# A change to a kernel

A Trainium2 kernel in raw Bass. Each change is traced through the code before it is run; then its result is given, and at the end why.

## The inputs

From the reference program:

~~~python
D_MODEL = 1024
BATCH = 1
SEQ = 512
DEPTH = 1
CONV_W = D_MODEL // 2
N_HEADS = 8
HEAD_DIM = (D_MODEL - CONV_W) // N_HEADS
ATTN_W = N_HEADS * HEAD_DIM
IN_COLS = 3 * CONV_W + 3 * ATTN_W
CONV_K = 3
D_FF = 2816
PLE_DIM = 256
DILATED_PAIRS = ((128, 1), (512, 4), (2048, 16))
BLOCK = 128
EPS = 1e-6
MIX_WIDTH = D_MODEL
A_HEADS = 4
A_DV = MIX_WIDTH // 2 // A_HEADS
A_DK = A_DV // 2
B_HEADS = 4
B_DV = MIX_WIDTH // 2 // B_HEADS
B_DK = B_DV // 2
A_QK = A_HEADS * A_DK
A_V = A_HEADS * A_DV
B_QK = B_HEADS * B_DK
B_V = B_HEADS * B_DV
GLA_RANK = 16
GLA_GATE_TEMP = 16.0
CONV_W_2 = 3
CHUNK = 64
IN_WIDTHS = (2 * A_QK, A_V, A_V, 4 * A_HEADS, B_QK, B_QK, B_V, B_V, 2 * GLA_RANK)
IN_COLS_2 = 2 * A_QK + A_V + A_V + 4 * A_HEADS + B_QK + B_QK + B_V + B_V + 2 * GLA_RANK
_drawn_inputs = setup_inputs
def setup_inputs(seed=0):
    out = dict(first_inputs(seed))
    for name, value in second_inputs(seed + 1).items():
        if name != "x":
            out[name + "_2"] = value
    return out
def setup_inputs(seed=0):
    import zlib
    import numpy as np
    out = dict(_drawn_inputs(seed))
    spreads = {}
    factors = {'conv_b': 7.12,
     'ffn_conv_b': 8.0,
     'g_ple': 6.096,
     'mlstm_conv_b_2': 4.954,
     'mlstm_norm_2': 3.201,
     'gla_b_2': 34.865,
     'ffn_conv_b_2': 6.084,
     'gla_norm_2': 5.644}
    for name, (base, spread) in spreads.items():
        noise = np.random.default_rng([zlib.crc32(name.encode()), seed]).standard_normal(out[name].shape)
        drawn = base * np.exp(spread * noise) if base else spread * noise
        out[name] = __import__('jax').numpy.asarray(drawn.astype(out[name].dtype))
    for name, factor in factors.items():
        out[name] = (out[name] * factor).astype(out[name].dtype)
    return out
~~~

## The kernel

This version passes the check below. Parts that the changes do not touch are left out, as marked.

~~~python
from contextlib import ExitStack
import concourse.bass as bass
from concourse import mybir
F32 = mybir.dt.float32
F32R = mybir.dt.float32r
ALU = mybir.AluOpType
ACT = mybir.ActivationFunctionType
P = 128
T = 512
NT = T // P
D = 1024
DK = D // P
DFF = 2816
FC = DFF // P
CW = 512
CK = CW // P
H1 = 8
HD = 64
H2 = 4
DV = 128
UW = 8 * P
NS = 4
# ... lines 23 to 37 left out
NPRM = _param_columns()
class Stage:
    def __init__(self, sem, base):
        self.sem = sem
        self.base = base
UNITS = {}
def _unit_table():
# ... lines 45 to 51 stand in the diff
    return at
NU = _unit_table()
DOWN_TILES = (6, 6, 5, 5)
def tokens(j, n=1):
    return slice(j * P, (j + n) * P)
def build(nc, dram, out, stop=None):
    ctx = ExitStack()
    with ctx:
        base = [(nc.sbuf_base + 63) // 64 * 64]
        def put(name, shape, dt, at=None):
            size = 4
            for s in shape[1:]:
                size *= s
            if at is None:
                at = base[0]
                base[0] += (size + 31) // 32 * 32
            return nc.alloc_sbuf_tensor_at(name, shape, dt, offset=at)
        KB = 1024
        X = put("X", [P, DK, T], F32)
# ... lines 71 to 73 left out
        A_at = base[0]
# ... lines 75 to 77 left out
        WH = put("WH", [P, NS, UW], F32R)
        WL = put("WL", [P, NS, UW], F32R)
        TMP_at = base[0]
        TMP = put("TMP", [P, 4, T], F32)
# ... lines 82 to 84 left out
        RS = put("RS", [P, T], F32)
        PRM = put("PRM", [P, NPRM], F32)
        CST = put("CST", [P, 3, P], F32)
        COL = put("COL", [P, 256], F32)
        assert base[0] <= nc.sbuf_usable_end, (base[0], nc.sbuf_usable_end)
        IDENT, INVD, BONE = (CST[:, i, :] for i in range(3))
        YH = put("YH", [P, DK, T], F32R, S_at)
        YL = put("YL", [P, DK, T], F32R, S_at + 16 * KB)
# ... lines 93 to 100 left out
        RC = COL[:, 252:256]
# ... lines 102 to 108 left out
        GH = put("GH", [P, DK, T], F32R, S_at)
        GL = put("GL", [P, DK, T], F32R, S_at + 16 * KB)
        R = S_at + 32 * KB
        VB = put("VB", [P, NT, CW], F32, R)
        YB = put("YB", [P, H2, T], F32, R + 8 * KB)
        AO = put("AO", [P, NT, CW], F32, R + 16 * KB)
        Q2 = put("Q2", [P, 2, T], F32, R + 24 * KB)
        K2 = put("K2", [P, 2, T], F32, R + 28 * KB)
        XG = put("XG", [P, 2, T], F32, R + 32 * KB)
        SA = put("SA", [P, 2, T], F32, R + 36 * KB)
        QB = put("QB", [P, 2, T], F32, R + 40 * KB)
        KB_ = put("KB", [P, 2, T], F32, R + 44 * KB)
        LM = put("LM", [P, 8 * P], F32, R + 48 * KB)
        AK = put("AK", [P, 2, T], F32, R + 52 * KB)
# ... lines 123 to 131 stand in the diff
        MIX = put("MIX", [P, DK, T], F32, S_at + 32 * KB)
        MIX2 = put("MIX2", [P, DK, T], F32, A_at)
        PS = ctx.enter_context(nc.psum_tensor("PS", [P, 8, T], F32))
        pb = [PS[:, i, :] for i in range(8)]
        def sem(name):
            return ctx.enter_context(nc.semaphore(name))
        def prm(name, i=0, rows=slice(0, P)):
            return PRM[rows, PCOLS[name] + i:PCOLS[name] + i + 1]
# ... lines 140 to 161 left out
        BSS, MSS, DN, NRM = COL[:, 128:144], COL[:, 144:160], COL[:, 164:172], COL[:, 172:204]
        CUM = (XG[:, 0, :], XG[:, 1, :], YB[:, 2, :], YB[:, 3, :])
        GATE = ((TMP[:, 2, :], TMP[:, 3, :]), (TMP[:, 0, :], TMP[:, 1, :]),
# ... lines 165 to 168 left out
        EPS_C, EPS64_C, ONE_C = prm("eps", 0), prm("eps", 1), prm("eps", 2)
        s_raw = [sem(f"s_raw{i}") for i in range(NS)]
        s_hi = sem("s_hi")
        s_split = sem("s_split")
        s_used = sem("s_used")
# ... lines 174 to 196 left out
        FS = {"ffn": {}, "ffn2": {}}
        for w in ("pad", "t1", "ta", "t3", "act", "up", "h", "sh", "sl"):
            s_chunk = sem(f"s_ffn_{w}")
            FS["ffn"][w], FS["ffn2"][w] = Stage(s_chunk, 0), Stage(s_chunk, FC)
        s_pin, s_ph, s_pl, s_pgt, s_sg, s_pm, s_ppj, s_pp = (
            sem(f"s_{w}") for w in ("pin", "ph", "pl", "pgt", "sg", "pm", "ppj", "pp"))
# ... lines 203 to 208 stand in the diff
        SBANK = (1, 6)
        PBANK = (2, 3, 7, 1)
        s_mix, s_mix2, s_bcc = sem("s_mix"), sem("s_mix2"), sem("s_bcc")
        (s_sel, s_row, s_rw8, s_gabs, s_stk, s_stt, s_cols, s_dup, s_kqf, s_gpr, s_lax, s_la, s_xg, s_lm) = (
            sem(f"s_{w}") for w in ("sel", "row", "rw8", "gabs", "stk", "stt", "cols", "dup", "kqf", "gpr", "lax",
                                      "la", "xg", "lm"))
        s_vb, s_aof, s_dd, s_ee, s_lv, s_gs, s_gb, s_sad, s_sao, s_go, s_oc, s_ybq = (
            sem(f"s_{w}") for w in ("vb", "aof", "dd", "ee", "lv", "gs", "gb", "sad", "sao", "go", "oc", "ybq"))
        s_apad, s_a1, s_a3, s_aqk, s_br, s_va, s_zero = (
            sem(f"s_{w}") for w in ("apad", "a1", "a3", "aqk", "br", "va", "zero"))
        s_bc, s_ms2, s_ad, s_w, s_sw, s_mo, s_hb, s_hf, s_hst, s_gn, s_y2, s_y2t, s_y2h, s_y2l = (
# ... lines 220 to 222 left out
        LIMIT = {"mixer1": UNITS["ffn"][0], "block1": UNITS["bva"][0]}.get(stop, NU)
# ... lines 224 to 237 left out
        def each_unit(eng, step, start=0, limit=LIMIT):
            for u0, iters, widths in runs(start, limit):
                n = len(widths)
                first = 1 if u0 == 0 or iters == 1 else 0
                if first:
                    for j in range(n):
                        step(u0, 0, n, j, widths[j])
                    if u0 == 0 and eng.engine == nc.sync.engine:
                        eng.dma_start(BT[:], dram["bias"]).then_inc(s_bt, 16)
                if iters > first:
                    with eng.Fori(first, iters) as i:
                        for j in range(n):
                            step(u0, i, n, j, widths[j])
        @block.sync
        def _(sp):
            for k in range(0, DK, 2):
                sp.dma_start(X[:, k:k + 2, :], dram["x"][:, k:k + 2, :]).then_inc(s_xin[k // 2], 16)
# ... lines 255 to 257 left out
            def load(u0, i, n, j, width):
                slot = (u0 + j) % NS
                wait(sp, s_split, i, n, u0 + j - NS + 1)
                if isinstance(i, int):
                    src = dram["w"][u0 + j + n * i, :, 0:width]
                else:
                    src = dram["w"][bass.ds(i * n + (u0 + j), 1), :, 0:width].rearrange("o p w -> p (o w)")
                sp.dma_start(RAW[:, slot, 0:width], src).then_inc(s_raw[slot], 16)
            each_unit(sp, load)
            last = {"mixer1": "ffn", "block1": "mix2"}.get(stop, "fpost")
            for k in range(DK):
                ge(sp, s_x[last], k + 1)
                sp.dma_start(out[:, k, :], X[:, k, :]).then_inc(s_out, 16)
            sp.wait_ge(s_out, 16 * DK)
        @block.gpsimd
        def _(pool):
            def split(u0, i, n, j, width):
                slot = (u0 + j) % NS
                wait(pool, s_used, i, n, u0 + j - NS + 1)
                wait(pool, s_raw[slot], i, 16 * n // NS, 16 * ((u0 + j) // NS + 1))
                nc.gpsimd.tensor_scalar(WH[:, slot, 0:width], RAW[:, slot, 0:width], 1.0, 1.0, ALU.mult, ALU.mult).then_inc(s_hi, 1)
                wait(pool, s_hi, i, n, u0 + j + 1)
                nc.gpsimd.tensor_tensor(WL[:, slot, 0:width], RAW[:, slot, 0:width],
                                        WH[:, slot, 0:width].bitcast(F32), ALU.subtract).then_inc(s_split, 1)
# ... lines 282 to 290 left out
            pool.wait_ge(s_used, UNITS["bva"][0])
# ... lines 292 to 294 left out
            def distance(h, l):
# ... lines 296 to 304 left out
                ref = x[:, :, b - 1:b].to_broadcast([P, T // (2 * b), 2 * b])
                nc.gpsimd.tensor_tensor(DIST[g % 3].rearrange("p (n w) -> p n w", w=2 * b), x, ref,
                                        ALU.subtract).then_inc(s_dd, 1)
            split_unit("ao", 0)
            split_unit("ao", 1)
            for l in range(NL):
                distance(0, l)
                if l == 2 or l == 5:
# ... lines 313 to 319 stand in the diff
                    split_unit(*u)
                for l in range(3, NL):
# ... lines 322 to 328 stand in the diff
                for m in tiles:
                    nc.gpsimd.tensor_tensor(mix[:, m, :], mix[:, m, :], RS[:], ALU.mult).then_inc(s_mn, 1)
            over_rms("post", MIX, s_mix, range(DK))
            each_unit(pool, split, UNITS["ffn2"][0] + NS, NU)
            over_rms("fpost", MIX2, s_mix2, range(OWN, DK))
        @block.tensor
        def _(pe):
            def mm3(o, lh, ll, rh, rl, start, stop):
                nc.tensor.matmul(o, lh, rh, start=start, stop=False)
                nc.tensor.matmul(o, lh, rl, start=False, stop=False)
                return nc.tensor.matmul(o, ll, rh, start=False, stop=stop)
            def ready(u):
                pe.wait_ge(s_split, u + 1)
            def col_tiles(u, slots, tiles, o, hi, lo, each=None, start=True, stop=True):
                s = u % NS
                for n, k in zip(slots, tiles):
                    if each is not None:
                        ge(pe, each, k + 1)
                    c = tokens(n)
                    ins = mm3(o, WH[:, s, c], WL[:, s, c], hi[:, k, :], lo[:, k, :],
                              start and n == slots[0], stop and n == slots[-1])
                return ins
            def col_unit(u, o, hi, lo, each=None):
                return col_tiles(u, range(DK), range(DK), o, hi, lo, each)
            def side_by_side(u0, banks, hi, lo, each, middle):
                for n in range(len(banks)):
                    ready(u0 + n)
                for k in range(DK):
                    ge(pe, each, k + 1)
                    for n, b in enumerate(banks):
# ... lines 359 to 361 left out
                        if k == DK - 1:
                            ins.then_inc(s_used, 1)
                            if n == 1:
                                middle()
            def row_unit(u, n, hi, lo, banks=4, each=None):
                s = u % NS
                if each is not None:
                    ge(pe, each, 2 * n + 2)
                for t in range(NT):
                    for kk in range(2):
                        k = 2 * n + kk
                        c = slice(kk * T, (kk + 1) * T)
                        ins = mm3(pb[banks + t], hi[:, k, tokens(t)], lo[:, k, tokens(t)], WH[:, s, c], WL[:, s, c],
                                  k == 0, k == DK - 1)
                return ins
# ... lines 377 to 385 left out
            u0 = UNITS["qk"][0]
# ... lines 387 to 470 left out
            def out_projection(name, each, free):
                for m in range(DK):
                    u = UNITS[name][0] + m
                    ready(u)
                    if m >= 2:
                        ge(pe, free, m - 1)
                    col_unit(u, pb[m % 2], YH, YL, each if m == 0 else None).then_inc(s_used, 1)
# ... lines 478 to 481 left out
            def ffn(f, norm, down, free):
                S, u0 = FS[f], UNITS[f][0]
# ... lines 484 to 497 left out
                u0 = UNITS[down][0]
# ... lines 499 to 572 left out
            for n in range(4):
                u = UNITS["ao"][0] + n
                ready(u)
                row_unit(u, n, GH, GL).then_inc(s_used, 1)
# ... lines 577 to 581 left out
            def level_step(h, j):
# ... lines 583 to 590 left out
                if n >= 2:
                    pe.wait_ge(s_sad, n - 1)
# ... lines 593 to 604 left out
            def mix_step(h, j):
                n = NT * h + j
                pe.wait_ge(s_sad, n + 1)
# ... lines 608 to 618 left out
            for h in range(H2):
                if h == 1:
                    pe.wait_ge(s_gr, H2)
                    key_query_units(1, 4)
                if h >= 2:
                    for m in range(2 * h - 4, 2 * h - 2):
                        u = UNITS["aqk"][0] + m
                        ready(u)
                        if m < 2:
                            pe.wait_ge(s_dup, 4)
                        else:
                            pe.wait_ge(s_apad, m - 1)
                        col_unit(u, pb[4 + m % 2], GH, GL).then_inc(s_used, 1)
                for j in range(NT + 1):
                    if j < NT:
# ... lines 634 to 649 stand in the diff
            def lstm_scores(n):
                h, j = divmod(n, NT)
                hp, ht = (h % 2) * HD, h // 2
                if j == 0:
                    if h == 0:
                        pe.wait_ge(s_zero, 32)
                        pe.wait_ge(s_sad, 4 * NT)
                        pe.wait_ge(s_sao, 4 * NT)
                    else:
                        pe.wait_ge(s_bcc, 2 * h)
# ... lines 660 to 664 left out
                if n == 0:
                    pe.wait_ge(s_aqk, 4)
                    pe.wait_ge(s_oc, H2)
                if n >= 2:
                    pe.wait_ge(s_sw, 2 * (n - 1))
                nc.tensor.matmul(pb[2 + n % 2], AK[hp:hp + HD, ht, tokens(j)], AQ[hp:hp + HD, ht, :],
                                 start=True, stop=True).then_inc(s_ms2, 1)
            def lstm_mix(n):
                h, j = divmod(n, NT)
# ... lines 674 to 680 stand in the diff
                    for i in tiles:
                        m = NT * d + i
                        first = j == (0 if d == 0 else i) and m % 3 == 0
# ... lines 684 to 704 stand in the diff
            statistic("fpost")
        @block.scalar
        def _(act):
            n_ac = [0]
            def link(ins):
                n_ac[0] += 1
                ins.then_inc(s_ac, 1)
                act.wait_ge(s_ac, n_ac[0])
            A = nc.scalar.activation
            def norm_tile(n, gain, i, per, j, hi, x=None, split=True):
                src = at(X, i, j, per) if x is None else x
                if split:
                    wait(act, s_x[n], i, per, j + 1)
                    A(at(hi, i, j, per), src, ACT.Copy, scale=prm_at(gain, 0, i, per, j)).then_inc(s_gh[n].sem, 1)
                wait(act, s_acc[n], i, per, j - 1)
                A(SQ[:, j % 2, :], src, ACT.Square).then_inc(s_sq[n].sem, 1)
            def norm_root(n, bank=6):
                ge(act, s_ms[n], 1)
                A(RS[:], pb[bank], ACT.Sqrt, bias=EPS_C).then_inc(s_sd[n].sem, 1)
            act.wait_ge(s_prm, 32)
            for k in range(DK):
                if k % 2 == 0:
                    act.wait_ge(s_xin[k // 2], 16)
                A(AH[:, k, :], X[:, k, :], ACT.Copy, scale=prm("g_mix", k)).then_inc(s_gh["mix"].sem, 1)
                if k >= 2:
                    ge(act, s_acc["mix"], k - 1)
                A(SQ[:, k % 2, :], X[:, k, :], ACT.Square).then_inc(s_sq["mix"].sem, 1)
            norm_root("mix")
            A(RC, pb[7][:, 0:NT], ACT.Sqrt, bias=EPS_C).then_inc(s_rcd, 1)
            def head_root(u):
                act.wait_ge(s_hms, u + 1)
                q = u < CK
                A(SC[:, u % 2, :], pb[2 + u % 2], ACT.Sqrt, bias=EPS64_C if q else EPS_C,
                  scale=1.0 if q else 1.0 / HD).then_inc(s_hsd, 1)
            for u in range(8):
# ... lines 740 to 742 left out
                A(TMP[:, 2 + u % 2, :], TMP[:, u % 2, :], ACT.Square).then_inc(s_zsq, 1)
# ... lines 744 to 750 left out
            act.wait_ge(s_used, UNITS["v"][0] + 4)
            for t in range(NT):
                A(V[:, t, :], pb[4 + t], ACT.Copy, scale=RC[:, t:t + 1]).then_inc(s_v, 1)
# ... lines 754 to 809 left out
            def ffn(f, norm, func, down):
                S = FS[f]
                norm_root(norm)
                def chunk(i, j):
                    wait(act, S["pad"], i, 2, j + 1)
                    wait(act, S["h"], i, 2, j - 1)
                    A(TMP[:, j, :], PAD[:, j, 0:T], ACT.Identity, bias=prm_at("fcb" + sfx, 0, i, 2, j),
                      scale=prm_at("fcw" + sfx, 0, i, 2, j)).then_inc(S["t1"].sem, 1)
# ... lines 818 to 827 left out
                u0 = UNITS[down][0]
# ... lines 829 to 893 left out
            def gate_exp(h):
                gate, log = GATE[h]
# ... lines 896 to 899 left out
                A(log, log, ACT.Exp, scale=-1.0).then_inc(s_gx, 1)
            def gate_log(h):
                act.wait_ge(s_gx, h + 1)
                A(GATE[h][1], GATE[h][1], ACT.Ln, bias=ONE_C).then_inc(s_lax, 1)
            gate_exp(0)
            gate_exp(1)
            A(ROW[2], ROW[2], ACT.Ln, bias=ONE_C[rows]).then_inc(s_rw8, 1)
# ... lines 907 to 909 left out
            act.wait_ge(s_used, UNITS["bvb"][0] + 2)
            for t in range(NT):
                A(VB[:, t, :], pb[4 + t], ACT.Copy, scale=RC[:, t:t + 1]).then_inc(s_vb, 1)
# ... lines 913 to 917 left out
            def decay_step(h, l):
# ... lines 919 to 922 left out
                A(d[:, :, 1, :], d[:, :, 1, :], ACT.Exp, scale=1.0 / 16.0).then_inc(s_ee, 1)
            def conv_pair(m):
                dst = (AQ if m < 2 else AK)[:, m % 2, :]
                act.wait_ge(s_apad, m + 1)
                A(dst, PAD[:, 0, 0:T], ACT.Identity, bias=prm("mcb", m), scale=prm("mcw", m)).then_inc(s_a1, 1)
                act.wait_ge(s_a3, m + 1)
                A(dst, dst, ACT.Silu).then_inc(s_aqk, 1)
            def head_out(h):
                act.wait_ge(s_go, NT * (h + 1))
                act.wait_ge(s_lv, NL * min(h + 1, H2))
                A(YB[:, h, :], pb[3], ACT.Copy).then_inc(s_oc, 1)
            for h in range(H2):
# ... lines 935 to 938 left out
                if h == 0:
                    gate_columns()
                    act.wait_ge(s_used, UNITS["ao"][0] + 4)
                    for t in range(NT):
                        A(AO[:, t, :], pb[4 + t], ACT.Sigmoid, scale=RC[:, t:t + 1]).then_inc(s_aof, 1)
# ... lines 944 to 946 left out
                for j in range(NT):
# ... lines 948 to 957 left out
                    if j == 3 and h < H2 - 1:
                        for l in range(3):
                            decay_step(h + 1, l)
                    act.wait_ge(s_gb, n + 1)
                    if n >= 2:
                        act.wait_ge(s_go, n - 1)
                    parts = [c for c in (slice(0, j * P), slice((j + 1) * P, T)) if c.stop > c.start]
                    for c in parts:
# ... lines 966 to 985 stand in the diff
                    if j == 0:
                        act.wait_ge(s_bc, h + 1)
                        act.wait_ge(s_ybq, 1)
                        if h:
                            act.wait_ge(s_ad, 2 * n)
                            act.wait_ge(s_w, 2 * n)
                        for d in range(2):
                            A(TMP[:, 2 + d, :], pb[d], ACT.Copy).then_inc(s_bcc, 1)
                        act.wait_ge(s_bcc, 2 * h + 2)
                    for d in range(2):
                        c = CG[:, j, d, h + H2 * d:h + H2 * d + 1]
                        act.wait_ge(s_ad, 2 * n + d + 1)
                        off = slice((j + 1) * P, T) if d == 0 else slice(0, j * P)
                        if off.stop > off.start:
                            A(WT[:, n % 2, d, off], TMP[:, 2 + d, off], ACT.Exp, bias=c)
# ... lines 1001 to 1023 stand in the diff
            norm_root("fpost")
        @block.vector
        def _(dve):
            V_ = nc.vector
            n_vc = [0]
            def link(ins):
                n_vc[0] += 1
                ins.then_inc(s_vc, 1)
                dve.wait_ge(s_vc, n_vc[0])
# ... lines 1033 to 1037 left out
            def add_square(n, i, per, j):
# ... lines 1039 to 1041 left out
                else:
                    wait(dve, s_acc[n], i, per, j)
                    V_.tensor_tensor(ACC[:], ACC[:], SQ[:, j % 2, :], ALU.add).then_inc(s_acc[n].sem, 1)
            def norm_reciprocal(n, columns=0):
                ge(dve, s_sd[n], 1)
                V_.reciprocal(RS[:], RS[:]).then_inc(s_rs[n].sem, 1)
                ge(dve, s_rs[n], 1)
                if columns:
                    dve.wait_ge(s_rcd, columns)
                    V_.reciprocal(RC, RC).then_inc(s_rc, 1)
# ... lines 1052 to 1058 left out
            def normed(u):
# ... lines 1060 to 1062 left out
                V_.scalar_tensor_tensor((QT if u < CK else KT)[:, u % CK, :], TMP[:, u % 2, :],
                                        prm("qg" if u < CK else "kg"), r, ALU.mult, ALU.mult).then_inc(s_qk, 1)
            for u in range(8):
                dve.wait_ge(s_used, gq + u + 1)
# ... lines 1067 to 1070 left out
                V_.tensor_tensor(TMP[:, u % 2, :], pb[u % 2], RS[:], ALU.mult).then_inc(s_z, 1)
# ... lines 1072 to 1074 left out
            def conv_c(j):
                dve.wait_ge(s_used, uc + 3 * j + 1)
                V_.tensor_tensor(TMP[:, 0, :], pb[(3 * j) % 2], RS[:], ALU.mult).then_inc(s_cuf, 1)
            def conv_x(j):
                dve.wait_ge(s_used, uc + 3 * j + 2)
                V_.tensor_tensor(TMP[:, 1, :], pb[(3 * j + 1) % 2], RS[:], ALU.mult).then_inc(s_cuf, 1)
                dve.wait_ge(s_cuf, 3 * j + 2)
                V_.tensor_tensor(PAD[:, 0, 2:T + 2], TMP[:, 0, :], TMP[:, 1, :], ALU.mult).then_inc(s_cx, 1)
            def conv_b(j):
# ... lines 1084 to 1087 left out
                dve.wait_ge(s_used, uc + 3 * j + 3)
                V_.tensor_tensor(t, t, pb[(3 * j + 2) % 2], ALU.mult).then_inc(s_cuf, 1)
                dve.wait_ge(s_cuf, 3 * j + 3)
                V_.tensor_tensor(YC[:, j, :], t, RS[:], ALU.mult).then_inc(s_yc, 1)
# ... lines 1092 to 1160 left out
            def ffn(f, norm, down):
                S, u0 = FS[f], UNITS[f][0]
# ... lines 1163 to 1196 left out
                u0 = UNITS[down][0]
# ... lines 1198 to 1255 left out
            V_.tensor_tensor(BRV, BRV, MB, ALU.add).then_inc(s_gabs, 1)
            def projected(pair, bank):
                for n in range(2):
                    dve.wait_ge(s_used, UNITS[f"kq{pair}"][0] + n + 1)
                    V_.tensor_tensor(KQ[pair][n], pb[bank + n], RS[:], ALU.mult).then_inc(s_dup, 1)
            def cumulated(h):
                dve.wait_ge(s_lax, h + 1)
                gate, L = GATE[h]
# ... lines 1264 to 1266 left out
                V_.tensor_tensor_scan(CUM[h][HD:P, 1:T], L[HD:P, 0:T - 1], L[HD:P, 0:T - 1], 0.0,
                                      ALU.add, ALU.min).then_inc(s_xg, 1)
# ... lines 1269 to 1288 left out
            def conv_tile(m):
                dve.wait_ge(s_used, UNITS["aqk"][0] + m + 1)
                if m:
                    dve.wait_ge(s_a3, m)
                V_.tensor_tensor(PAD[:, 0, 1:T + 1], pb[4 + m % 2], RS[:], ALU.mult).then_inc(s_apad, 1)
                dst = (AQ if m < 2 else AK)[:, m % 2, :]
                dve.wait_ge(s_apad, m + 1)
# ... lines 1296 to 1298 left out
                V_.scalar_tensor_tensor(dst, PAD[:, 0, 2:T + 2], prm("mcw", 8 + m), dst,
                                        ALU.mult, ALU.add).then_inc(s_a3, 1)
            masked = TMP[:, 0:2, :].rearrange("p a (l c) -> p (a l) c", c=P)
            for h in range(H2):
# ... lines 1303 to 1305 left out
                if h == 1:
                    cumulated(2)
                    cumulated(3)
                    dve.wait_ge(s_xg, H2)
# ... lines 1310 to 1313 left out
                for j in range(NT):
                    n = NT * h + j
                    dve.wait_ge(s_gs, n + 1)
                    if n >= 2:
                        dve.wait_ge(s_go, n - 1)
                    link(V_.tensor_tensor(masked, PS[:, SBANK[n % 2]:SBANK[n % 2] + 2, :].rearrange(
                                              "p a (l c) -> p (a l) c", c=P),
                                          LM.rearrange("p (l c) -> p l c", c=P), ALU.mult))
# ... lines 1322 to 1351 stand in the diff
                h, j = divmod(n, NT)
                if j == 0:
                    dve.wait_ge(s_bcc, 2 * h + 2)
                if n >= 2:
                    dve.wait_ge(s_mo, n - 1)
                for d in range(2):
                    c = CG[:, j, d, h + H2 * d:h + H2 * d + 1]
                    V_.scalar_tensor_tensor(WT[:, n % 2, d, tokens(j)], TMP[:, 2 + d, tokens(j)], c, NEG[:, d, :],
                                            ALU.add, ALU.add).then_inc(s_ad, 1)
            def weighted(n):
                j = n % NT
                dve.wait_ge(s_ms2, n + 1)
                for d in range(2):
                    dve.wait_ge(s_w, 2 * n + d + 1)
                    c = slice(j * P, T) if d == 0 else slice(0, (j + 1) * P)
                    w = WT[:, n % 2, d, c]
# ... lines 1368 to 1379 stand in the diff
                link(ins)
# ... lines 1381 to 1407 stand in the diff
            for m in range(DK):
                dve.wait_ge(s_mn, m + 1)
                V_.tensor_tensor(X[:, m, :], X[:, m, :], MIX[:, m, :], ALU.add).then_inc(s_x["ffn2"].sem, 1)
                if m:
                    low("ffn2", "fpre2", (m - 1) // 2, 2, (m - 1) % 2, AH, AL)
                    add_square("ffn2", (m - 1) // 2, 2, (m - 1) % 2)
            low("ffn2", "fpre2", 3, 2, 1, AH, AL)
            add_square("ffn2", 3, 2, 1)
            ffn("ffn2", "ffn2", "down2")
            norm_reciprocal("fpost")
            dve.wait_ge(s_mix2, DK)
            for m in range(DK):
# ... lines 1420 to 1423 left out
                V_.tensor_tensor(X[:, m, :], X[:, m, :], MIX2[:, m, :], ALU.add).then_inc(s_x["fpost"].sem, 1)
def _masks(np):
# ... lines 1426 to 1434 left out
    bias = (log[:, None] - slopes[None, :, None] * np.maximum(dist, 0)[:, None]).astype(np.float32)
# ... lines 1436 to 1446 left out
def _column_units(np, w):
    k, c = w.shape
    return w.reshape(k // P, P, c // P, P).transpose(2, 1, 0, 3).reshape(c // P, P, k)
def _row_units(np, w):
    return w.reshape(4, 2, P, T).transpose(0, 2, 1, 3).reshape(4, P, 2 * T)
# ... lines 1452 to 1460 left out
def _layout(np, a):
# ... lines 1462 to 1464 left out
    conv = np.stack([_column_units(np, x) for x in (cc, cx, cb)], axis=1).reshape(12, P, UW)
    gate_up = lambda x, y: np.stack([_column_units(np, x), _column_units(np, y)], axis=1).reshape(2 * FC, P, UW)
    proj = _column_units(np, g("w_ple_proj")).reshape(2, 4, P, 2 * P).transpose(0, 2, 1, 3).reshape(2, P, UW)
    o = np.cumsum([0, 512, 512, 512, 16, 256, 256, 512, 512, 32])
    aqk, av, ao, ag, bq, bk, bv, br, blr = (w2[:, o[i]:o[i + 1]] for i in range(9))
    small = np.zeros((D, P), w2.dtype)
    small[:, 0:4], small[:, 4:8] = ag[:, 0:4], ag[:, 8:12]
    small[:, 32:36], small[:, 36:40] = ag[:, 4:8], ag[:, 12:16]
    small[:, 64:96] = blr
    ubk, ubq, ubv = _column_units(np, bk), _column_units(np, bq), _row_units(np, bv)
    w = np.concatenate([
# ... lines 1476 to 1482 stand in the diff
        gw[16 * d:16 * d + 16, :, d] = g("gla_w2_2")[d].reshape(16, H2, HD)
    prm = np.zeros((P, NPRM), np.float32)
    def put(name, v, rows=slice(0, P)):
        prm[rows, PCOLS[name]:PCOLS[name] + v.shape[1]] = v
    cols = lambda v: v.reshape(-1, P).T
    taps = lambda v: np.concatenate([cols(x) for x in v], axis=1)
    put("eps", np.repeat(np.array([[EPS, HD * EPS, 1.0, 0.0]], np.float32), P, axis=0))
    for name, src in (("g_mix", "g_mix"), ("g_ffn", "g_ffn"), ("g_ple", "g_ple"), ("pre2", "norm_mix_pre_2"),
                      ("post2", "norm_mix_post_2"), ("fpre2", "norm_ffn_pre_2"), ("fpost2", "norm_ffn_post_2"),
                      ("g_oc", "g_out_conv"), ("g_oa", "g_out_attn"), ("cb", "conv_b"), ("mcb", "mlstm_conv_b_2"),
                      ("fcb", "ffn_conv_b"), ("fcb2", "ffn_conv_b_2"), ("mnorm", "mlstm_norm_2"),
                      ("gnorm", "gla_norm_2")):
        put(name, cols(g(src).reshape(-1)))
    for name, src in (("cw", "conv_w"), ("mcw", "mlstm_conv_w_2"), ("fcw", "ffn_conv_w"), ("fcw2", "ffn_conv_w_2")):
# ... lines 1497 to 1504 left out
def kernel(**inputs):
# ... lines 1506 to 1509 left out
    w, gw, prm = _layout(np, a)
    consts, bias, masks, sel, neg = _masks(np)
# ... lines 1512 to 1516 left out
    dram = {k: nc.dram_tensor(f"in_{k}", v.shape, F32, kind="ExternalInput").ap() for k, v in arrays.items()}
# ... lines 1518 to 1522 left out
~~~

## The check

Each version is built for the chip and then run in the instruction-level simulator with its race detector on. The run must end, and the outputs must be finite and agree with the reference within bounds. A version can fail by a data race, a semaphore race, a deadlock, NaN or inf, wrong values, a read of memory that it has not written, or a refusal by the build. The simulator fills memory that was never written with NaN and refuses most reads of bytes that still belong to an earlier tile. The race detector takes semaphore waits and drains, with what follows from them, as order. Queue order serves between TensorE's matmuls and transposes, except in the row-tile case below; on another engine it does not order a compute instruction's write after an earlier compute instruction's read, whatever the distance. It also counts as data races, when nothing orders them, two engines on one PSUM bank and 32-partition quadrant, reads included; two matmuls from different row tiles of one tiling mode into one bank and quadrant; and two Pool instructions in which different Q7 cores both read or both write the same 16 partitions, the cores being counted from each operand's start partition. A wait on an engine's compute instruction covers its earlier compute instructions. Most reads of SBUF or PSUM bytes last written under another tensor's name are refused, padding included.

## Change 1, to the kernel above

~~~diff
--- before.py
+++ after.py
@@ -45,7 +45,7 @@
     at = 0
     for name, n in (("qk", 8), ("v", 4), ("conv", 12), ("wo", 8), ("ffn", 2 * FC), ("down", 32),
                     ("pproj", 2), ("pgate", 8),
-                    ("bva", 2), ("small", 1), ("bvb", 2), ("kq0", 2), ("ao", 4), ("kq1", 2), ("aqk", 4), ("br", 4), ("av", 4),
+                    ("bva", 2), ("small", 1), ("bvb", 2), ("kq0", 2), ("ao", 4), ("kq1", 2), ("aqk", 4), ("av", 4), ("br", 4),
                     ("wo2", 8), ("ffn2", 2 * FC), ("down2", 32)):
         UNITS[name] = (at, n)
         at += n
@@ -123,9 +123,10 @@
         QS = put("QS", [P, 7, T], F32, A_at)
         KS = put("KS", [P, 7, T], F32, A_at + 14 * KB)
         AQ = put("AQ", [P, 2, T], F32, A_at + 28 * KB)
-        BR = put("BR", [P, NT, CW], F32, A_at)
+        BR = put("BR", [P, H2, T], F32, A_at)
         VA = put("VA", [P, NT, H2, DV + 1], F32, A_at + 8 * KB)
-        YM = put("YM", [P, NT, CW], F32, R + 24 * KB)
+        NUM = put("NUM", [P, 2 * NT, DV + 1], F32, A_at + 17 * KB)
+        YM = put("YM", [P, H2, T], F32, R + 24 * KB)
         SEL = put("SEL", [P, 8 * P], F32, R + 48 * KB)
         NEG = put("NEG", [P, 2, P], F32, R + 32 * KB)
         WT = put("WT", [P, 2, 2, T], F32, R + 36 * KB)
@@ -203,6 +204,11 @@
         DIST = (TMP[:, 2, :], TMP[:, 3, :], ACC[:])
         s_gr = sem("s_gr")
         s_gx = sem("s_gx")
+        s_brr, s_bsr, s_ym, s_yg = sem("s_brr"), sem("s_bsr"), sem("s_ym"), sem("s_yg")
+        s_num = sem("s_num")
+        s_ybr = sem("s_ybr")
+        s_y2p = sem("s_y2p")
+        TBANK = (7, 0, 1, 7, 0, 1, 7, 4)
         s_mn = sem("s_mn")
         OWN = 3
         s_lz = sem("s_lz")
@@ -313,7 +319,7 @@
                     split_unit("ao", 2 + l // 5)
             for h, first, second in ((1, (("kq1", 0), ("kq1", 1), ("aqk", 0)), (("aqk", 1), ("aqk", 2))),
                                      (2, (("aqk", 3),), ()),
-                                     (3, (("br", 0), ("br", 1)), (("br", 2), ("br", 3)))):
+                                     (3, (("av", 0), ("av", 1)), (("av", 2), ("av", 3)))):
                 for l in range(3):
                     distance(h, l)
                 for u in first:
@@ -322,7 +328,17 @@
                     distance(h, l)
                 for u in second:
                     split_unit(*u)
-            each_unit(pool, split, UNITS["av"][0], UNITS["ffn2"][0] + NS)
+            pool.wait_ge(s_bsr, 1)
+            for h in range(H2):
+                y = YB[:, h, :].rearrange("p (i c) -> p i c", i=NT)
+                r = BSS[:, NT * h:NT * h + NT].rearrange("p (i o) -> p i o", o=1).to_broadcast([P, NT, DV])
+                nc.gpsimd.tensor_tensor(y, y, r, ALU.mult).then_inc(s_ybr, 1)
+            each_unit(pool, split, UNITS["br"][0], UNITS["wo2"][0] + NS)
+            for m in range(H2):
+                pool.wait_ge(s_y2h, m + 1)
+                nc.gpsimd.tensor_tensor(YL[:, H2 + m, :], BR[:, m, :], YH[:, H2 + m, :].bitcast(F32),
+                                        ALU.subtract).then_inc(s_y2p, 1)
+            each_unit(pool, split, UNITS["wo2"][0] + NS, UNITS["ffn2"][0] + NS)
             def over_rms(n, mix, done, tiles):
                 ge(pool, s_rs[n], 1)
                 pool.wait_ge(done, DK)
@@ -634,16 +650,12 @@
                         level_step(h, j)
                     if j:
                         mix_step(h, j - 1)
-            for name, done in (("br", None), ("av", s_br)):
-                for n in range(4):
-                    u = UNITS[name][0] + n
-                    ready(u)
-                    if n == 0:
-                        pe.wait_ge(s_apad, 4)
-                        pe.wait_ge(s_sad, NT * H2)
-                        if done is not None:
-                            pe.wait_ge(done, NT)
-                    row_unit(u, n, GH, GL).then_inc(s_used, 1)
+            pe.wait_ge(s_apad, 4)
+            pe.wait_ge(s_sad, NT * H2)
+            for n in range(4):
+                u = UNITS["av"][0] + n
+                ready(u)
+                row_unit(u, n, GH, GL).then_inc(s_used, 1)
             def state_bank(d, i):
                 n = NT * d + i
                 return PS[:, 4 + n // 3, (n % 3) * (DV + 1):(n % 3 + 1) * (DV + 1)]
@@ -674,7 +686,7 @@
                 if n == 0:
                     pe.wait_ge(s_va, NT + 1)
                 if j == 0 and h:
-                    pe.wait_ge(s_hf, h)
+                    pe.wait_ge(s_num, h)
                 for d in range(2):
                     pe.wait_ge(s_sw, 2 * n + d + 1)
                     tiles = range(j, NT) if d == 0 else range(0, j + 1)
@@ -684,21 +696,71 @@
                         ins = nc.tensor.matmul(state_bank(d, i), WT[:, n % 2, d, tokens(i)], VA[:, j, h, :],
                                                start=first, stop=(j == NT - 1), skip_group_check=True)
                 ins.then_inc(s_mo, 1)
+            def output_gate(n):
+                m, third = divmod(n, 3)
+                u = UNITS["br"][0] + m
+                if third == 0:
+                    ready(u)
+                    if m:
+                        pe.wait_ge(s_brr, m)
+                    else:
+                        pe.wait_ge(s_va, NT)
+                ks = (range(0, 3), range(3, 6), range(6, 8))[third]
+                ins = col_tiles(u, ks, ks, pb[7], GH, GL, start=(third == 0), stop=(third == 2))
+                if third == 2:
+                    ins.then_inc(s_used, 1)
+            def turn_output(n):
+                if n < H2:
+                    pe.wait_ge(s_ybr, n + 1)
+                else:
+                    pe.wait_ge(s_ym, n - H2 + 1)
+                if 3 <= n < 7:
+                    pe.wait_ge(s_yg, n - 2)
+                src = YB[:, n, :] if n < H2 else YM[:, n - H2, :]
+                for i in range(NT):
+                    ins = nc.tensor.transpose(pb[TBANK[n]][:, tokens(i)], src[:, tokens(i)], IDENT)
+                ins.then_inc(s_y2t, 1)
             for n in range(NT * H2 + 1):
                 if n < NT * H2:
                     lstm_scores(n)
+                if n < 3 * H2:
+                    output_gate(n)
+                elif n == 3 * H2 + 1:
+                    pe.wait_ge(s_brr, H2)
+                    pe.wait_ge(s_bcc, 2 * H2)
+                    for m in range(3):
+                        turn_output(m)
+                elif n == 3 * H2 + 2:
+                    turn_output(3)
+                elif n == 3 * H2 + 3:
+                    for m in range(4, 7):
+                        turn_output(m)
                 if n:
                     lstm_mix(n - 1)
-            pe.wait_ge(s_hf, H2)
-            pe.wait_ge(s_w, 2 * NT * H2)
-            for b in (4, 5, 6, 7, 0, 1, 2, 3):
-                pe.wait_ge(s_y2, 1 if b >= CK else 2)
-                for i in range(NT):
-                    src = YM[:, i, tokens(b)] if b < CK else YB[:, b - CK, tokens(i)]
-                    ins = nc.tensor.transpose(pb[b][:, tokens(i)], src, IDENT)
-                ins.then_inc(s_y2t, 1)
-            pe.wait_ge(s_y2l, DK)
-            out_projection("wo2", s_y2l, s_mix)
+            pe.wait_ge(s_sw, 2 * NT * H2)
+            pe.wait_ge(s_y2l, 2)
+            u0 = UNITS["wo2"][0]
+            order = (4, 5, 6, 7, 0, 1, 2, 3)
+            for n in range(NS):
+                ready(u0 + n)
+            for q, k in enumerate(order):
+                if q == 5:
+                    pe.wait_ge(s_num, H2)
+                    turn_output(7)
+                if k >= H2:
+                    pe.wait_ge(s_y2p, k - H2 + 1)
+                else:
+                    pe.wait_ge(s_y2l, k + 1)
+                for n in range(NS):
+                    s = (u0 + n) % NS
+                    ins = mm3(pb[n], WH[:, s, tokens(k)], WL[:, s, tokens(k)], YH[:, k, :], YL[:, k, :],
+                              q == 0, q == DK - 1)
+                    if q == DK - 1:
+                        ins.then_inc(s_used, 1)
+            for m in range(NS, DK):
+                ready(u0 + m)
+                pe.wait_ge(s_mix, m - NS + 1)
+                col_unit(u0 + m, pb[m % NS], YH, YL).then_inc(s_used, 1)
             statistic("post")
             ge(pe, s_sd["post"], 1)
             ffn("ffn2", "ffn2", "down2", s_mix2)
@@ -966,20 +1028,24 @@
                         ins = A(SA[:, j % 2, c], pb[0][:, c], ACT.Copy)
                     ins.then_inc(s_sao, 1)
             head_out(H2 - 1)
-            act.wait_ge(s_used, UNITS["br"][0] + 4)
-            for t in range(NT):
-                A(BR[:, t, :], pb[4 + t], ACT.Silu, scale=RC[:, t:t + 1]).then_inc(s_br, 1)
             act.wait_ge(s_sad, 4 * NT)
             act.wait_ge(s_lv, 36)
             act.dma_start(SEL[:], dram["selectors"]).then_inc(s_zero, 16)
             act.dma_start(NEG[:], dram["negmask"]).then_inc(s_zero, 16)
             act.wait_ge(s_ybq, 1)
-            link(A(BSS, BSS, ACT.Sqrt, bias=EPS_C, scale=1.0 / DV))
-            A(BSS, BSS, ACT.Copy).then_inc(s_gn, 1)
+            A(BSS, BSS, ACT.Sqrt, bias=EPS_C, scale=1.0 / DV).then_inc(s_gn, 1)
             act.wait_ge(s_used, UNITS["av"][0] + 4)
             for t in range(NT):
                 A(VA[:, t, :, 0:DV], pb[4 + t].rearrange("p (h c) -> p h c", h=H2), ACT.Copy,
                   scale=RC[:, t:t + 1]).then_inc(s_va, 1)
+            def high_gated(heads):
+                for m in heads:
+                    act.wait_ge(s_yg, m + 1)
+                    A(YH[:, H2 + m, :], BR[:, m, :], ACT.Copy).then_inc(s_y2h, 1)
+            def high_turned(heads):
+                for m in heads:
+                    act.wait_ge(s_y2t, H2 + m + 1)
+                    A(YH[:, m, :], pb[TBANK[H2 + m]], ACT.Copy, scale=prm("mnorm", m)).then_inc(s_y2h, 1)
             for n in range(NT * H2 + 1):
                 if n < NT * H2:
                     h, j = divmod(n, NT)
@@ -1001,23 +1067,37 @@
                         A(WT[:, n % 2, d, tokens(j)], WT[:, n % 2, d, tokens(j)], ACT.Exp).then_inc(s_w, 1)
                 if n and n % NT == 0:
                     h = n // NT - 1
+                    act.wait_ge(s_mo, n)
+                    if h:
+                        act.wait_ge(s_hf, h)
+                    for b, c in ((0, 3), (1, 3), (2, 2)):
+                        ins = A(NUM[:, 3 * b:3 * b + c, :].rearrange("p q c -> p (q c)"),
+                                PS[:, 4 + b, 0:c * (DV + 1)], ACT.Copy)
+                    ins.then_inc(s_num, 1)
+                    act.wait_ge(s_num, h + 1)
                     act.wait_ge(s_hb, h + 1)
                     for i in range(NT):
                         m = NT + i
-                        bank = PS[:, 4 + m // 3, (m % 3) * (DV + 1):(m % 3) * (DV + 1) + DV]
-                        ins = A(TMP[:, h % 2, tokens(i)], bank, ACT.Copy, scale=DN[:, m:m + 1])
+                        ins = A(TMP[:, h % 2, tokens(i)], NUM[:, m, 0:DV], ACT.Copy, scale=DN[:, m:m + 1])
                     ins.then_inc(s_hst, 1)
-            act.wait_ge(s_ybq, 2)
-            link(A(MSS, MSS, ACT.Sqrt, bias=EPS_C, scale=1.0 / DV))
-            A(MSS, MSS, ACT.Copy).then_inc(s_gn, 1)
-            for n, b in enumerate((4, 5, 6, 7, 0, 1, 2, 3)):
-                act.wait_ge(s_y2t, n + 1)
-                A(YH[:, b, :], pb[b], ACT.Copy, scale=prm("mnorm" if b < CK else "gnorm", b % CK)
-                  ).then_inc(s_y2h, 1)
+                if n == 3 * H2 + 1:
+                    act.wait_ge(s_brr, H2)
+                    for m in range(H2):
+                        A(BR[:, m, :], BR[:, m, :], ACT.Silu).then_inc(s_br, 1)
+                    act.wait_ge(s_ybq, 2)
+                    A(MSS[:, 0:3 * NT], MSS[:, 0:3 * NT], ACT.Sqrt, bias=EPS_C, scale=1.0 / DV).then_inc(s_gn, 1)
+                if n == 3 * H2 + 2:
+                    high_gated(range(0, 3))
+                if n == 3 * H2 + 3:
+                    high_gated(range(3, 4))
+                    high_turned(range(0, 3))
+            act.wait_ge(s_ybq, 3)
+            A(MSS[:, 3 * NT:], MSS[:, 3 * NT:], ACT.Sqrt, bias=EPS_C, scale=1.0 / DV).then_inc(s_gn, 1)
+            high_turned(range(3, 4))
             for m in range(DK):
                 act.wait_ge(s_used, UNITS["wo2"][0] + m + 1)
-                norm_tile("post", None, m // 2, 2, m % 2, None, x=pb[m % 2], split=False)
-                A(MIX[:, m, :], pb[m % 2], ACT.Copy, scale=prm("post2", m)).then_inc(s_mix, 1)
+                norm_tile("post", None, m // 2, 2, m % 2, None, x=pb[m % NS], split=False)
+                A(MIX[:, m, :], pb[m % NS], ACT.Copy, scale=prm("post2", m)).then_inc(s_mix, 1)
             norm_root("post")
             x_tiles("ffn2", "fpre2", AH)
             ffn("ffn2", "ffn2", ACT.Gelu_apprx_tanh, "down2")
@@ -1322,30 +1402,26 @@
                     V_.tensor_reduce(SA[:, j % 2, tokens(j)], masked.rearrange("p l c -> p c l"),
                                      mybir.AxisListType.X, ALU.add).then_inc(s_sad, 1)
                     dve.wait_ge(s_sad, n + 1)
-            def head_squares(y, sums):
+            def head_squares(y, h, sums, scratch):
+                link(V_.tensor_tensor(scratch, y[:, h, :], y[:, h, :], ALU.mult))
+                return V_.tensor_reduce(sums[:, NT * h:NT * h + NT], scratch.rearrange("p (i c) -> p i c", i=NT),
+                                        mybir.AxisListType.X, ALU.add)
+            def gated(h):
                 for i in range(NT):
-                    link(V_.tensor_tensor(TMP[:, 2, :], y[:, i, :], y[:, i, :], ALU.mult))
-                    ins = V_.tensor_reduce(sums[:, H2 * i:H2 * i + H2],
-                                           TMP[:, 2, :].rearrange("p (h c) -> p h c", h=H2),
-                                           mybir.AxisListType.X, ALU.add)
-                    if i < NT - 1:
-                        link(ins)
-                ins.then_inc(s_ybq, 1)
-            def gated(y, r, gate, by_head):
-                for i in range(NT):
-                    for h in range(H2):
-                        c = slice(h * DV, (h + 1) * DV)
-                        g, v = (H2 * h + i, y[:, h, tokens(i)]) if by_head else (H2 * i + h, y[:, i, c])
-                        ins = V_.scalar_tensor_tensor(v, v, r[:, g:g + 1], gate[:, i, c], ALU.mult, ALU.mult)
-                ins.then_inc(s_y2, 1)
+                    ins = V_.scalar_tensor_tensor(YM[:, h, tokens(i)], YM[:, h, tokens(i)],
+                                                  MSS[:, NT * h + i:NT * h + i + 1], AO[:, i, tokens(h)],
+                                                  ALU.mult, ALU.mult)
+                ins.then_inc(s_ym, 1)
             dve.wait_ge(s_oc, H2)
-            head_squares(YB, BSS)
+            for h in range(H2):
+                ins = head_squares(YB, h, BSS, TMP[:, 2, :])
+                if h < H2 - 1:
+                    link(ins)
+            ins.then_inc(s_ybq, 1)
             dve.wait_ge(s_gs, 4 * NT)
             V_.memset(VA[:, :, :, DV:DV + 1], 1.0).then_inc(s_va, 1)
             dve.wait_ge(s_gn, 1)
-            link(V_.reciprocal(BSS, BSS))
-            dve.wait_ge(s_br, NT)
-            gated(YB, BSS, BR, True)
+            V_.reciprocal(BSS, BSS).then_inc(s_bsr, 1)
             dve.wait_ge(s_zero, 32)
             dve.wait_ge(s_go, 4 * NT)
             def exponents(n):
@@ -1368,12 +1444,9 @@
                     V_.scalar_tensor_tensor(w, pb[2 + n % 2][:, c], 0.125, w, ALU.mult, ALU.mult
                                             ).then_inc(s_sw, 1)
             def state_out(h):
-                dve.wait_ge(s_mo, NT * (h + 1))
-                for b, c in ((0, 3), (1, 3), (2, 2)):
-                    v = PS[:, 4 + b, 0:c * (DV + 1)].rearrange("p (q c) -> p q c", c=DV + 1)
-                    ins = V_.tensor_copy(DN[:, 3 * b:3 * b + c], v[:, :, DV])
-                link(ins)
-                link(V_.scalar_tensor_tensor(DN, DN, -1.0, DN, ALU.mult, ALU.max))
+                dve.wait_ge(s_num, h + 1)
+                den = NUM[:, :, DV]
+                link(V_.scalar_tensor_tensor(DN, den, -1.0, den, ALU.mult, ALU.max))
                 for d in range(2):
                     m = DN[:, NT * d:NT * d + NT]
                     ins = V_.tensor_tensor(m, m, CG[:, :, 2 + d, h + H2 * d], ALU.max)
@@ -1381,27 +1454,51 @@
                 V_.reciprocal(DN, DN).then_inc(s_hb, 1)
                 dve.wait_ge(s_hst, h + 1)
                 for i in range(NT):
-                    bank = PS[:, 4 + i // 3, (i % 3) * (DV + 1):(i % 3) * (DV + 1) + DV]
-                    ins = V_.scalar_tensor_tensor(YM[:, i, h * DV:(h + 1) * DV], bank, DN[:, i:i + 1],
+                    ins = V_.scalar_tensor_tensor(YM[:, h, tokens(i)], NUM[:, i, 0:DV], DN[:, i:i + 1],
                                                   TMP[:, h % 2, tokens(i)], ALU.mult, ALU.add)
                 ins.then_inc(s_hf, 1)
                 dve.wait_ge(s_hf, h + 1)
+                ins = head_squares(YM, h, MSS, TMP[:, h % 2, :])
+                if h >= 2:
+                    ins.then_inc(s_ybq, 1)
+            def gate_read(m):
+                dve.wait_ge(s_used, UNITS["br"][0] + m + 1)
+                V_.tensor_tensor(BR[:, m, :], pb[7], RS[:], ALU.mult).then_inc(s_brr, 1)
+            def yb_gated(heads):
+                for m in heads:
+                    dve.wait_ge(s_y2t, m + 1)
+                    dve.wait_ge(s_br, H2)
+                    V_.scalar_tensor_tensor(BR[:, m, :], pb[TBANK[m]], prm("gnorm", m), BR[:, m, :],
+                                            ALU.mult, ALU.mult).then_inc(s_yg, 1)
+            def low_turned(heads):
+                for m in heads:
+                    dve.wait_ge(s_y2h, H2 + m + 1)
+                    V_.scalar_tensor_tensor(YL[:, m, :], pb[TBANK[H2 + m]], prm("mnorm", m),
+                                            YH[:, m, :].bitcast(F32), ALU.mult, ALU.subtract).then_inc(s_y2l, 1)
             for n in range(NT * H2 + 1):
+                if n and n % 3 == 0 and n <= 3 * H2:
+                    gate_read(n // 3 - 1)
                 if n < NT * H2:
                     exponents(n)
                 if n:
                     weighted(n - 1)
                     if n % NT == 0:
                         state_out(n // NT - 1)
+                if n == 3 * H2 + 1:
+                    yb_gated(range(0, 3))
+                if n == 3 * H2 + 2:
+                    yb_gated(range(3, 4))
+                    dve.wait_ge(s_gn, 2)
+                    link(V_.reciprocal(MSS[:, 0:3 * NT], MSS[:, 0:3 * NT]))
+                    for h in range(3):
+                        gated(h)
+                if n == 3 * H2 + 3:
+                    low_turned(range(0, 3))
             V_.memset(PAD[:, 1, 0:1], 0.0)
-            head_squares(YM, MSS)
-            dve.wait_ge(s_gn, 2)
-            link(V_.reciprocal(MSS, MSS))
-            gated(YM, MSS, AO, False)
-            for n, b in enumerate((4, 5, 6, 7, 0, 1, 2, 3)):
-                dve.wait_ge(s_y2h, n + 1)
-                V_.scalar_tensor_tensor(YL[:, b, :], pb[b], prm("mnorm" if b < CK else "gnorm", b % CK),
-                                        YH[:, b, :].bitcast(F32), ALU.mult, ALU.subtract).then_inc(s_y2l, 1)
+            dve.wait_ge(s_gn, 3)
+            link(V_.reciprocal(MSS[:, 3 * NT:], MSS[:, 3 * NT:]))
+            gated(3)
+            low_turned(range(3, 4))
             for m in range(DK):
                 add_square("post", m // 2, 2, m % 2)
             norm_reciprocal("post")
@@ -1476,7 +1573,7 @@
         _column_units(np, wq), _column_units(np, wk), _row_units(np, wv), conv, _column_units(np, g("w_out")),
         gate_up(g("w_gate"), g("w_up")), _down_units(np, g("w_down")), proj, _column_units(np, g("w_ple_gate")),
         ubv[0:2], _column_units(np, small), ubv[2:4], ubk[0:1], ubq[0:1], _row_units(np, ao), ubk[1:2], ubq[1:2],
-        _column_units(np, aqk), _row_units(np, br), _row_units(np, av), _column_units(np, g("w_out_2")),
+        _column_units(np, aqk), _row_units(np, av), _column_units(np, br), _column_units(np, g("w_out_2")),
         gate_up(g("ffn_w_gate_2"), g("ffn_w_up_2")), _down_units(np, g("ffn_w_down_2"))], axis=0)
     gw = np.zeros((32, H2, 2, HD), w2.dtype)
     for d in range(2):
~~~

### Trace

1. Hunks in order.
- `_unit_table` and `_layout`: "av" moves before "br"; `br` goes from `_row_units` to `_column_units`.
- Tensors: `BR` becomes [P,H2,T] at A_at, `NUM` is new at A_at+17K, `YM` becomes [P,H2,T].
- New semaphores s_brr, s_bsr, s_ym, s_yg, s_num, s_ybr, s_y2p; `TBANK`.
- Pool: av splits in the level loop, `YB` scaled by `BSS`, br splits, `YL[:, 4:8]`.
- PE: av only after the heads; `output_gate` in bank 7 inside the LSTM loop; `turn_output`; wo2 over banks 0 to 3, first four units side by side.
- ACT: BR evacuation removed; `NUM` copies, Silu, `high_gated`, `high_turned`.
- DVE: per-head squares, `gate_read`, `yb_gated`, `gated`, `low_turned`.

2. Unit order. Table: aqk 4, av 4, br 4, wo2 8. `_layout` concatenates aqk, av, br, wo2. The Pool tuple list for h=3 names av 0 to 3, then `each_unit` runs from br to wo2+4, then on from wo2+4. The sequence is continuous. `col_tiles` reads `WH[:, s, tokens(n)]` with contraction tile k, which suits column units, and the output is channels by tokens.

3. Space. `BR` takes 8192 B (0 to 8K). `VA` is 4·4·129·4 = 8256 B from 8192 to 16448. `NUM` starts at 17408 and takes 8·129·4 = 4128 B, ending at 21536, below `AQ` at 28672. No overlap. The three NUM copies fill q 0-2, 3-5 and 6-7, so all eight rows are written before any read.

4. Does `YH`/`YL` overwrite GH/GL, which share S_at, while br units still read them? The first YH write is `high_gated(0)`, behind s_yg 1, behind `dve.wait_ge(s_br, H2)`, behind `act.wait_ge(s_brr, H2)`, behind `gate_read(3)`, which waits for s_used of br's fourth unit. All GH/GL reads are then complete.

5. Bank 7 handover. The av units write banks 4 to 7. ACT empties them:
`for t in range(NT): A(VA[:, t, :, 0:DV], pb[4 + t]..., ).then_inc(s_va, 1)`; t=3 reads bank 7 and is ACT's fourth increment. DVE also increments: `V_.memset(VA[:, :, :, DV:DV + 1], 1.0).then_inc(s_va, 1)`. The total is 5, and `lstm_mix(0)` waits for `NT + 1`. But `output_gate(0)` does `pe.wait_ge(s_va, NT)`, which is 4, then starts a matmul into `pb[7]`.
Question: can 4 arrive before the t=3 read ends? The memset plus t=0, 1, 2 make 4, which leaves bank 7 still to be read.

6. Is there another order that closes it? At n=0 the PE runs `lstm_scores(0)`: waits s_zero 32 (DMAs that ACT issues before the VA copies), s_sad, s_sao, s_aqk 4, s_oc; all are signalled by work ahead of the VA copies. `ready(br0)` waits on Pool's split, which follows `pool.wait_ge(s_bsr, 1)` and s_used of the first av unit; none is an ACT VA copy. The wait for `NT + 1` sits in `lstm_mix(0)`, issued at n=1, after `output_gate(0)`. Lines 660 to 664 are left out and are not guessed at.

7. Which four increments meet it? s_bsr comes from the DVE reciprocal, later on DVE than the memset, and PE reaches the wait only after `ready(br0)`, hence after s_bsr. So the memset is always in the count. The value 4 then proves exactly t=0 to 2. The last `A(VA[:, 3...], pb[7])` is unordered with the first matmul into bank 7. The PSUM page of the Trainium skill says that a TensorE write and a ScalarE read of one bank and quadrant must be kept apart by a semaphore, and the detector counts that as a data race. Because the memset is fixed in the count, this is a wait one too low rather than a true choice among increments, although two engines increment the semaphore.

8. Other bank uses. TBANK (7,0,1,7,0,1,7,4): turns 0 to 2 wait s_brr 4 (bank 7 read) and s_bcc 8 (banks 0, 1 copied). Turns 3 to 6 wait s_yg 1 to 4, each the DVE read of the bank used three turns earlier. Turn 7 waits s_num 4, so bank 4 has been copied. Side-by-side wo2 waits s_sw 32 for banks 2, 3 and s_y2l 2 for banks 0, 1. Later units wait s_mix m-3 before reusing a bank. These hold.

9. Deadlock. n=12: `gate_read(3)` needs `output_gate(11)`, issued at n=11. n=13: PE turns 0 to 2 need s_ybr, s_brr 4 and s_bcc 8; ACT emits Silu after s_brr; DVE `yb_gated` follows. n=14: turn 3 waits s_yg 1; DVE reaches `gated` after s_gn 2, which ACT gives after s_ybq 2 (head 2's squares, n=12). n=15: turns 4 to 6, `high_turned`, `low_turned` proceed in that order. The split of wo2+3 needs all br units used, which n=11 gives; s_y2p then follows s_y2h 1 to 4. Nothing cycles.

10. Values. `BSS` index NT·h+i matches `YB[:, h, tokens(i)]`; `gated` uses `AO[:, i, tokens(h)]`, head h of token tile i; gnorm is per channel after the transpose. TMP[:, h%2] as square scratch is rewritten by ACT only at h+2, behind s_hb. GpSimd touches only SBUF here.

11. Weighing. One fault stands: `pe.wait_ge(s_va, NT)` is one short because the memset shares the semaphore, so bank 7 is written without order against ACT's fourth VA read. It exists on every schedule by the order graph, whatever the timing. A report against the semaphore with two incrementing engines is the second possibility. The forecast is a data race on PSUM bank 7.

Verdict before the run: it fails with a data race (chance of passing: 10 in 100).

### Result

The version failed with a data race.

~~~text
PsumBankConflict: PSUM bank conflict (core 0): PE WRITE(PS) and the earlier Activation READ(PS) both use PSUM bank 7, partitions 0-31, and nothing orders them: the earlier instruction is Activation instruction #429 and engine PE is only synchronized with Activation instructions through #428.
Prior Instruction I-5861 : ACT Activation out=[dt.float32@VA_97_set+1548:[[2064, 128], [129, 4], [1, 128]]] in=[dt.float32@PS_set+3584:[[4096, 128], [1, 512]], 0, dt.float32@COL_64_set+255:[[256, 128], [1, 1]], 0] func=ActivationFunctionType.Copy  update:S[s_va]++1
Current Instruction I-3950 :  PE Matmult wait:S[s_va]>=4 out=[dt.float32@PS_set+3584:[[4096, 128], [1, 512]]] in=[dt.float32r@GH_80_set:[[4096, 128], [1, 512]], dt.float32r@WH_55_set+3072:[[4096, 128], [1, 128]]] start_tensor_calc=True stop_tensor_calc=False tile_size=(128, 128) tile_position=(0, 0) 
~~~

## Trying a fix

Steps 5 and 7 found this fault: the matmul waits `s_va>=4` while Activation #429, offset 3584 of `PS`, still reads bank 7. PE is ordered only through #428, `t=2`. The repair must count all five increments, as `lstm_mix(0)` already does.

~~~diff
--- before.py
+++ after.py
@@ -705,5 +705,5 @@
                         pe.wait_ge(s_brr, m)
                     else:
-                        pe.wait_ge(s_va, NT)
+                        pe.wait_ge(s_va, NT + 1)
                 ks = (range(0, 3), range(3, 6), range(6, 8))[third]
                 ins = col_tiles(u, ks, ks, pb[7], GH, GL, start=(third == 0), stop=(third == 2))
~~~

Five is the sum of four ACT copies and one DVE memset, so the wait now covers the bank 7 read whatever their order. No new deadlock arises: the av units, the copies and the memset are all issued ahead of anything that needs `output_gate(0)`. Later `s_brr` waits guard the next bank 7 writes. The remaining risk is a second race or wrong value in the large rearrangement, hidden by the early stop, or one resting on left-out lines. Chance of passing: 84 in 100.

The patched version passed the check.

The patched version passed, so the checker accepts the bank 7 handover and reports no fault behind it; it was not run on a chip. The patch cures the fault. It gives up only an overlap of the first `output_gate` matmuls with the t=3 copy, an overlap that bank 7 does not allow. A separate semaphore for the memset would also do, with the wait in `lstm_mix(0)` split to match.

## Why change 1 failed

The deciding rule comes from the message and the PSUM page of the Trainium skill: two engines that share a bank and quadrant need semaphore order. Before the change, the printed code next wrote bank 7 in the final transposes, after `lstm_mix(0)` had waited for `NT + 1`. On a chip an overlap raises `PSUM_COLLISION` and corrupts reads, and the count of 4 can release PE just as that read begins. No chip was run.

The trace in hindsight. The forecast before the run was right. Steps 5 to 7 decided it, and they hold: they placed the memset in the count and found one read left out.

The result settles the doubt in step 11: the report is a PSUM bank conflict, not a semaphore race. The patched version, which differs in one printed line alone, agrees with steps 8 and 9, where the other bank reuses and the waits were judged sound, as far as the checker goes. Step 6 left lines 660 to 664 open, and a wait there could have closed the gap; the message shows that none does, since PE is ordered with Activation only through #428. The trace named no second fault.

To carry over. When a wait hands a PSUM bank or any other buffer to a new user, count every producer of that semaphore, and check that the awaited value cannot be reached before the last conflicting access, read or write, has ended.
